# A change to a kernel

A Trainium2 kernel in raw Bass. Each change is traced through the code before it is run; then its result is given, and at the end why.

## The inputs

From the reference program:

~~~python
D_MODEL = 1024
BATCH = 1
SEQ = 512
DEPTH = 1
DEC_BATCH = 8
DEC_SEQ = 1
PAST_LEN = 2048
PAGE_SIZE = 128
D_MIX = 2 * D_MODEL
D_ATTN = D_MIX // 2
D_SSM = D_MIX - D_ATTN
MLA_HEADS = 8
QK_NOPE = 128
QK_ROPE = 64
V_HEAD = D_ATTN // MLA_HEADS
Q_RANK = 384
KV_RANK = 256
ROPE_THETA = 10000.0
SOFTMAX_SCALE = (QK_NOPE + QK_ROPE) ** -0.5
SSD_HEADDIM = 64
SSD_HEADS = D_SSM // SSD_HEADDIM
SSD_GROUPS = 2
HEADS_PER_GROUP = SSD_HEADS // SSD_GROUPS
D_STATE = 128
CONV_W = 4
CONV_DIM = D_SSM + 2 * SSD_GROUPS * D_STATE
CHUNK = 128
Q_BLOCK = 128
EPS = 1e-6
NEG_BIG = -1e30
SPLIT_POINTS = (Q_RANK,
                Q_RANK + KV_RANK,
                Q_RANK + KV_RANK + QK_ROPE,
                Q_RANK + KV_RANK + QK_ROPE + D_ATTN,
                Q_RANK + KV_RANK + QK_ROPE + D_ATTN + D_SSM,
                Q_RANK + KV_RANK + QK_ROPE + D_ATTN + D_SSM + CONV_DIM)
D_IN_PROJ = SPLIT_POINTS[-1] + SSD_HEADS
kernel_name = 'hymba_mla_ssd_decode_step'
~~~

The reference program's inputs, by name, type and shape:

~~~text
x_prompt: float32 [1, 512, 1024]
x_sample: float32 [8, 1, 1024]
cache_ckv: float32 [1, 160, 128, 256]
cache_krope: float32 [1, 160, 128, 64]
state_conv: float32 [1, 8, 3, 1536]
state_ssm: float32 [1, 8, 16, 64, 128]
page_table: int32 [8, 16]
norm_pre: float32 [1, 1024]
w_in: float32 [1, 1024, 4304]
q_a_norm: float32 [1, 384]
w_q_b: float32 [1, 384, 1536]
kv_a_norm: float32 [1, 256]
w_uk: float32 [1, 256, 8, 128]
w_uv: float32 [1, 256, 8, 128]
conv_w: float32 [1, 4, 1536]
conv_b: float32 [1, 1536]
dt_bias: float32 [1, 16]
a_log: float32 [1, 16]
d_skip: float32 [1, 16]
ssm_norm: float32 [1, 1024]
w_out: float32 [1, 2048, 1024]
norm_post: float32 [1, 1024]
~~~

## The kernel

This version passes the check below. Parts that the changes do not touch are left out, as marked.

~~~python
import concourse.bass as bass
from concourse import mybir
from contextlib import ExitStack
F = mybir.dt.float32
R = mybir.dt.float32r
I32 = mybir.dt.int32
ALU = mybir.AluOpType
ACT = mybir.ActivationFunctionType
AX = mybir.AxisListType
P = 128
D = 1024
NT, NB = 512, 8
# ... lines 13 to 17 left out
SH, HD, GR, NS = 16, 64, 2, 128
CH, NCH = 128, 4
XT = 12
# ... lines 21 to 26 left out
TILES = ([("qa", k) for k in range(3)] + [("c", k) for k in range(2)] + [("kd", 0)]
         + [("z", k) for k in range(4)] + [("x", k) for k in range(XT)] + [("z", k) for k in range(4, 16)])
# ... lines 29 to 32 left out
for _it in ITEMS:
    UNIT0.append(_u)
    _u += {"in": 2, "qb": 4, "out": _it[3] if _it[0] == "out" else 0}[_it[0]]
UNIT0.append(_u)
NIN_UNITS = UNIT0[NIN]
NSTEP = 2 * NPAGE
SLOT = [divmod(16 * 19 + 3 + 32 * n // 3, 16) for n in range(NSTEP)]
VSLOT = [divmod(min(16 * 19 + 32 * (n + 1) // 3 + 10, 16 * NIN - 1), 16) for n in range(NSTEP - 1)]
C_PRE, C_QA, C_KV, C_CW, C_CB, C_D, C_SN, C_PN = 0, 8, 11, 13, 61, 73, 81, 89
NCOL = 97
M_ID, M_ONE, M_TRI, M_MQ, M_ML = range(5)
T_E0, T_E1, T_RQ, T_RK = range(4)
NORM_TILES = [8, 3, 2, 4, 4, 16]
NORM_WIDTH = [D, QR, KVR, 512, 512, D]
SQ0 = [sum(NORM_TILES[:i]) for i in range(7)]
SUMS = [3, 2, 1, 0, 0, 12]
SUM0 = [sum(SUMS[:i]) for i in range(7)]
INV0 = [0, 2, 4, 6, 7, 8]
SHARE = 5
LAST = ((0, 4), (4, 7), (7, 8))
NOUT = 16
TOT0 = [0, 2, 4, 6, 6, 7]
RING = [("k", 0), ("k", 1)]
for _h in range(H):
# ... lines 57 to 63 stand in the diff
SSM_HIGH = {5: (0, 1), 6: (2, 3), 7: (4, 5, 6, 7)}
SSM_LOW = {5: (0, 1), 6: (2, 3), 7: (4, 5), 8: (6, 7)}
(X_KR, X_DT, X_AC, X_ACT, X_CK, X_RQ, X_QL, X_SELF) = (1, 2, 3, 4, 5, 6, 10, 11)
ZT = {}
XI = {}
for _i, _it in enumerate(ITEMS[:NIN]):
    if _it[0] == "in" and TILES[_it[1]][0] in "zx":
        (ZT if TILES[_it[1]][0] == "z" else XI)[TILES[_it[1]][1]] = _i
TB = TT * 4
A_, B_, C_, D_, K_ = 0, 16 * TB, 32 * TB, 44 * TB, 56 * TB
F_ = K_ + 4 * TB
G_ = F_ + 24576
H_ = G_ + 36864
def build(nc, a):
    ctx = ExitStack()
    BASE = (nc.sbuf_base + 63) // 64 * 64
    def at(name, shape, dt, off):
        return nc.alloc_sbuf_tensor_at(name, shape, dt, offset=BASE + off).ap()
    def sem(name):
        return ctx.enter_context(nc.semaphore(name))
    xw_hi = at("xw_hi", [P, KD, TT], R, A_)
    xw_lo = at("xw_lo", [P, KD, TT], R, A_ + 8 * TB)
    xdt = at("xdt", [P, NCH, D], F, A_)
    st = at("st", [P, NCH, D], F, A_ + 16384)
# ... lines 88 to 102 left out
    aexp = at("aexp", [P, SH], F, B_ + 11 * TB + 704)
    w_ukT = at("w_ukT", [P, H, KVR], F, B_ + 12 * TB)
    xbc = at("xbc", [P, XT, TT], F, C_)
# ... lines 106 to 113 left out
    q = at("q", [P, XT, TT], F, D_)
# ... lines 115 to 124 left out
    v = at("v", [P, NCH, H * VH], F, F_)
    pt = at("pt", [P, 1280], F, F_ + 16384)
    ea = at("ea", [P, 2, NT - CH], F, F_ + 21504)
    page = at("page", [P, 4, 4, 576], F, G_)
    dec = ([at(f"dec{k}", [P, NT], F, G_ + 24576 + 2048 * k) for k in range(4)]
           + [at("dec4", [P, NT], F, H_), at("dec5", [P, NT], F, H_ + 5 * TB)])
    cbt = at("cbt", [P, GR, NT], F, G_ + 16384)
    btok = at("btok", [P, NCH, GR, NS], F, G_ + 20480)
    stS = at("stS", [P, XT, 3, NB], F, H_ + TB)
    cvs = at("cvs", [P, 2, XT, NB], F, H_ + 5 * TB + 1024)
    kn = at("kn", [P, 2, NT], F, G_ + 10240)
    pr = at("pr", [P, 2, 1280], F, G_)
    w_uv = [at(f"w_uv{s}", [P, 2, 512], F, G_ + 4096 * s) for s in range(2)]
    w_uk = at("w_uk", [P, 2, 2, NOPE], F, G_ + 14336)
    xres_g = at("xres_g", [P, 7, TT], F, G_)
    r_pre = at("r_pre", [P, TT], F, H_)
    xres_u = at("xres_u", [P, TT], F, H_ + TB)
    u = [at("u0", [P, TT], F, H_ + TB), at("u1", [P, TT], F, H_ + 2 * TB)]
    sq = [at("sq0", [P, TT], F, H_ + 3 * TB), at("sq1", [P, TT], F, H_ + 4 * TB)]
    xdte = [at("xdte0", [P, 512], F, H_ + 3 * TB), at("xdte1", [P, 512], F, H_ + 4 * TB)]
    sqs = at("sqs", [P, TT], F, H_ + 5 * TB)
    psm = at("psm", [P, 2, P], F, H_ + 3 * TB)
    ptb = at("ptb", [P, 2, P], F, H_ + 4 * TB)
    o_lat = at("o_lat", [P, KVR], F, H_ + 5 * TB)
    o = H_ + 6 * TB
    small = {}
    for name, shape in (("cm", [P, 5, P]), ("cols", [P, NCOL]), ("rows", [P, 2, SH]), ("qlp", [P, 2, NB, 32]),
                        ("qrl", [P, NB, 32]), ("qru", [P, NB, 32]), ("ckbc", [P, 2, KVR]), ("olT", [P, 2, 2, P]),
                        ("xlast", [P, XT, 11]), ("dtt", [P, 80]), ("nacum", [P, 64]), ("toend", [P, 64]),
                        ("ealast", [P, 64]), ("nmh", [P, 2, NPAGE + 1]), ("alpha", [P, NSTEP]), ("rs", [P, NSTEP]), ("lsum", [P, 2]), ("epsc", [P, 1]), ("nmx", [P, 8]),
                        ("rsum", [P, 8])):
        n = 4
        for s in shape[1:]:
            n *= s
        small[name] = at(name, shape, F, o)
        if name == "cm":
            CM_ = o
        if name == "qlp":
            dxs = at("dxs", [P, 2, 8, NB], F, o)
        if name == "ckbc":
            yt = at("yt", [P, NT], F, o)
            prod = at("prod", [P, 4, NS], F, o)
        if name == "olT":
            gacc = at("gacc", [P, NT], F, o)
        if name == "qru":
            ys = at("ys", [P, 8, NB], F, o)
            gs = at("gs", [P, 8, NB], F, o + 256)
            gq = at("gq", [P, 8, NB], F, o + 512)
            zs = at("zs", [P, 8, NB], F, o + 512)
            gsum = at("gsum", [P, GR, NB], F, o + 768)
        o += (n + 31) // 32 * 32
    ptab = at("ptab", [1, NB * NPAGE], I32, o)
    o += 512
    assert BASE + o <= nc.sbuf_usable_end, (BASE + o, nc.sbuf_usable_end)
    cm, cols, rows, qlp, qrl, qru = (small[k] for k in ("cm", "cols", "rows", "qlp", "qrl", "qru"))
    ckbc, olT, xlast, dtt, nacum, toend, ealast = (small[k] for k in ("ckbc", "olT", "xlast", "dtt", "nacum", "toend", "ealast"))
    nmh, alpha, rs, lsum, epsc, nmx, rsum = (small[k] for k in ("nmh", "alpha", "rs", "lsum", "epsc", "nmx", "rsum"))
    ident_r = at("ident_r", [P, P], R, CM_ + 4 * P * M_MQ)
    mask_r = at("mask_r", [P, P], R, CM_ + 4 * P * M_ML)
    def col(c):
        return cols[:, c:c + 1]
    pm = ctx.enter_context(nc.psum_tensor("pm", [P, 4, 512], F))
    px = ctx.enter_context(nc.psum_tensor("px", [P, 4, 512], F))
    ac_dram = nc.dram_tensor("ac_dram", [NCH, SH, CH], F, kind="Internal").ap()
    ds_dram = nc.dram_tensor("ds_dram", [2, SH, NB], F, kind="Internal").ap()
    bc_dram = nc.dram_tensor("bc_dram", [4 * NB, NS], F, kind="Internal").ap()
    s_const = sem("const_loaded")
    s_x = [sem(f"x_loaded{k}") for k in range(4)]
    s_wl = [sem(f"w_loaded{s}") for s in range(4)]
    s_uk = sem("w_ukT_loaded")
    s_pt = sem("page_table_loaded")
    s_pl = [sem(f"page_loaded{s}") for s in range(4)]
    s_out = sem("stored")
    s_acd, s_dsd, s_bcd = sem("acum_in_dram"), sem("dts_in_dram"), sem("bc_in_dram")
    s_dx, s_sts = sem("dx_loaded"), sem("conv_state_loaded")
    s_ea, s_bcs = [sem(f"ea_loaded{s}") for s in range(2)], [sem(f"bcs_loaded{s}") for s in range(2)]
# ... lines 201 to 209 stand in the diff
    a_qhi, a_dt, a_silu, a_tap = sem("qn_hi_done"), sem("dt_exp_done"), sem("silu_done"), sem("conv_tap_done")
    a_prob, a_ptb, a_zs = sem("sample_prob_done"), sem("ptb_copied"), sem("z_silu_done")
    a_cvs, a_bct, a_cp, a_dx = sem("conv_sample_silu"), sem("bc_t_copied"), sem("b_cb_copied"), sem("dx_exp_done")
    a_ea, a_dec, a_h, a_mhi = sem("ea_done"), sem("decay_done"), sem("state_decayed"), sem("mix_hi_done")
    a_v, a_p, a_ring = sem("v_copied"), sem("probs_done"), sem("ring_read")
    v_xlo, v_wlo, v_r, v_ev = sem("xw_lo_done"), sem("w_lo_done"), sem("norm_factor_done"), sem("projection_out")
    v_sqb, v_fs = sem("square_part_summed"), sem("qa_out_scaled")
    v_wpart = sem("first_w_lo_parts")
    v_order, v_aux, v_qa, v_qlo, v_ck = sem("vector_order"), sem("aux_read"), sem("qa_scaled"), sem("qn_lo_done"), sem("ckv_done")
    v_rq, v_dt, v_conv, v_smx, v_ol = (sem("q_rope_done"), sem("dt_steps"), sem("conv_done"), sem("sample_max_done"),
                                       sem("o_lat_read"))
    v_cs, v_xdt, v_st, v_dm, v_y = sem("conv_sample_done"), sem("xdt_done"), sem("states_done"), sem("decay_cb_done"), sem("y_done")
    v_dot = sem("sample_dots_done")
    a_shi, v_h, v_dx = sem("ssm_hi_done"), sem("sample_states_done"), sem("sample_dx_done")
    v_mlo, v_zs, a_zh = sem("mix_lo_done"), sem("sample_gated_copied"), sem("sample_gated_high")
    v_os, v_m, v_rs, v_mix, v_fin = sem("o_sample_gated"), sem("max_done"), sem("row_sum_done"), sem("attn_gated"), sem("y_out_done")
    g_init, g_sq, g_last = sem("pool_init"), sem("squares_used"), sem("xlast_saved")
    g_acm, g_n, g_gate, g_order = sem("acum_masked"), sem("probs_normed"), sem("ssm_gated"), sem("pool_order")
    p_acc, p_half, p_ss, p_aux = sem("acc_full"), sem("out_first_half_used"), sem("square_totals"), sem("aux_full")
    p_sc, p_tr, p_pv, p_pn = sem("page_scored"), sem("prob_transposed"), sem("o_lat_transposed"), sem("page_values_done")
    v_upd = sem("o_lat_updated")
    v_scaled, g_scaled, g_fin = sem("out_scaled"), sem("last_out_scaled"), sem("last_out_done")
    p_tot, g_xe, v_gs, v_sn = sem("group_total"), sem("x_to_end_done"), sem("sample_gated"), sem("sample_normed")
# ... lines 233 to 244 left out
    def quads(s, b):
        return [SLOT_QUADS[s][b]] if b in SLOT_QUADS.get(s, ()) else []
# ... lines 247 to 260 left out
    def _(sp):
# ... lines 262 to 297 left out
        for i in range(NIN):
# ... lines 299 to 302 left out
            if i == 15:
                sp.wait_ge(v_dt, 5)
# ... lines 305 to 307 left out
            if i == 31:
                sp.wait_ge(a_silu, XT)
# ... lines 310 to 317 left out
        def load_acb(h):
            if h >= 6:
                sp.wait_ge(p_y, (h - 6) // 2 + 1)
            sp.dma_start(dec[h % 6].rearrange("p (c l) -> p c l", c=NCH),
                         ac_dram[:, h, :].partition_broadcast(P)).then_inc(s_acb[h % 6], 16)
        def load_ea(t):
            if t >= 2:
                sp.wait_ge(v_y, t - 1)
            for hh in range(2):
                sp.dma_start(ea[64 * hh:64 * hh + 64, t % 2, :].rearrange("p (c l) -> p c l", c=NCH - 1),
                             ac_dram[1:NCH, 2 * t + hh, :].partition_broadcast(64)).then_inc(s_ea[t % 2], 16)
# ... lines 329 to 340 left out
        def store_state(b):
            sp.wait_ge(v_h, 8 * b + 8)
            sp.dma_start(a["o_ssms"][b], hring[b]).then_inc(s_hs0 if b < 2 else s_hst, 16)
# ... lines 344 to 367 left out
        sp.wait_ge(g_last, XT)
        sp.dma_start(a["o_xlast"], xlast).then_inc(s_out, 16)
# ... lines 370 to 372 left out
        sp.wait_ge(v_st, 2 * NCH)
        sp.dma_start(a["o_ssm"], st[:, NCH - 1, :]).then_inc(s_ssm, 16)
# ... lines 375 to 377 left out
        sp.wait_ge(p_st, 2 * NCH)
# ... lines 379 to 400 left out
        sp.wait_ge(s_hs0, 32)
# ... lines 402 to 439 left out
    def _(act):
# ... lines 441 to 454 left out
        def square(inst, j, src):
# ... lines 456 to 459 left out
            if inst in (3, 4):
                t = n - SQ0[3]
                act.wait_ge(p_st, 2 * NCH)
# ... lines 463 to 478 left out
        def out_root(h):
            act.wait_ge(p_ss, 7 + h)
            act.activation(r_pre[:, halves[h]], px[:, h, 0:HALF], ACT.Sqrt, bias=epsc, scale=1.0 / D).then_inc(a_rt, 1)
        def root(inst, dst):
            for h in range(2):
                act.wait_ge(p_ss, (2 * inst if inst < 5 else 6) + h + 1)
                act.activation(dst[:, halves[h]], px[:, h, 0:HALF], ACT.Sqrt, bias=epsc, scale=1.0 / NORM_WIDTH[inst])\
                   .then_inc(a_rt, 1)
        def group_root(g, dst):
            act.wait_ge(p_ring, RING_AT["sum", g] + 1)
            act.activation(dst[:, 0:NT], pm[:, bank(("sum", g)), :], ACT.Sqrt, bias=epsc, scale=1.0 / NORM_WIDTH[3 + g])\
               .then_inc(a_ring, 1)
        def tap(t):
# ... lines 492 to 494 left out
            act.activation(u[t % 2][:, 0:NT], xbc[:, t, 0:NT], ACT.Copy, scale=col(C_CW + 4 * t + 3)).then_inc(a_tap, 1)
        def silu_x(t):
            act.wait_ge(v_conv, t + 1)
            act.wait_ge(g_last, t + 1)
            act.activation(xbc[:, t, 0:NT], u[t % 2][:, 0:NT], ACT.Silu, bias=col(C_CB + t)).then_inc(a_silu, 1)
# ... lines 500 to 507 left out
        def sample_exp(n):
            g, p = n // NPAGE, n % NPAGE
            act.wait_ge(v_smx, n + 1)
            act.activation(alpha[:, n:n + 1], nmh[:, g, p:p + 1], ACT.Exp, bias=nmh[:, g, p + 1:p + 2], scale=-1.0)\
# ... lines 512 to 514 left out
            act.activation(psm[:, n % 2, :], px[:, n % 2, 0:P], ACT.Exp, bias=nmh[:, g, p + 1:p + 2],
# ... lines 516 to 519 left out
        def x_high(k):
            act.wait_ge(s_x[k // 2], 16)
            act.activation(xw_hi[:, k, :], xraw[:, k, :], ACT.Copy, scale=col(C_PRE + k)).then_inc(a_xhi, 1)
# ... lines 523 to 539 left out
        for i in range(NIN):
# ... lines 541 to 557 left out
            if i == 6:
                root(2, r_kv)
                for k in range(3):
                    act.wait_ge(v_qa, k + 1)
                    act.activation(qn_hi[:, k, :], first[:, k, :], ACT.Copy, scale=col(C_QA + k)).then_inc(a_qhi, 1)
            if i == 10:
                act.wait_ge(v_dt, 1)
                act.activation(dtw[:, 3, :], dtw[:, 2, :], ACT.Exp).then_inc(a_dt, 1)
                act.wait_ge(s_rows, 16)
                act.activation(aexp, rows[:, 1, :], ACT.Exp).then_inc(a_dt, 1)
            if i == 11:
                act.wait_ge(s_const, 16)
                act.activation(mask_r, cm[:, M_MQ, :], ACT.Copy).then_inc(a_mask, 1)
                act.wait_ge(a_mask, 1)
                act.activation(ident_r, cm[:, M_ID, :], ACT.Copy).then_inc(a_mask, 1)
            if i == 12:
                act.wait_ge(v_dt, 4)
                act.activation(dtw[:, 3, 0:64], dtw[:, 1, 0:64], ACT.Exp).then_inc(a_dt, 1)
                act.activation(ealast, dtw[:, 2, 0:64], ACT.Exp).then_inc(a_dt, 1)
            if i == 17:
                for t in range(4):
                    silu_z(t)
            for t in range(1, XT + 2, 2):
                if i == XI[1] + t:
                    for k in (t - 3, t - 2):
                        if k >= 0:
                            silu_x(k)
                if i == XI[1] + t + 1:
                    for k in (t - 1, t):
                        if k < XT:
                            tap(k)
            if i in (ZT[7] + 1, ZT[11] + 1):
                for t in range(4, 8) if i == ZT[7] + 1 else range(8, 12):
                    silu_z(t)
                if i == ZT[11] + 1:
                    act.wait_ge(v_cs, 1)
                    act.wait_ge(g_last, XT)
                    act.activation(xbc[:, 0:8, NT:TT], cvs[:, 0, 0:8], ACT.Silu).then_inc(a_cvs, 1)
# ... lines 596 to 603 stand in the diff
            for t in range(4 * (n % 2), 4 * (n % 2) + 4):
                act.activation(hring[b][:, t, :], hring[b][:, t, :], ACT.Copy, scale=dxs[:, 1, t, b:b + 1]).then_inc(a_h, 1)
        def gated_square(t):
            act.wait_ge(g_gate, t + 1)
            square(3 + t // 4, t % 4, xbc[:, t, 0:NT])
        def exp_ea(t):
            act.wait_ge(s_ea[t % 2], 32 * (t // 2 + 1))
            act.activation(ea[:, t % 2, :], ea[:, t % 2, :], ACT.Exp).then_inc(a_ea, 1)
        def copy_v(n):
            act.wait_ge(p_v, n + 1)
            act.activation(v[:, n % 4, 512 * (n // 4):512 * (n // 4) + 512], pm[:, 2 + n % 2, :], ACT.Copy).then_inc(a_v, 1)
        def copy_k(h):
            act.wait_ge(p_ring, RING_AT["k", h] + 1)
            if h >= 2:
                act.wait_ge(p_s, 4 * (h - 1))
            act.activation(kn[:, h % 2, :], pm[:, bank(("k", h)), :], ACT.Copy).then_inc(a_ring, 1)
        def exps(h, b):
            n_ = 4 * h + b
            act.wait_ge(v_m, n_ + 1)
            if h >= 2:
                act.wait_ge(p_ring, RING_AT["t", h - 2, 3] + 1)
            i0, n, k = poff(b), P * (b + 1), 4 * (h % 2) + b
            act.activation(pr[:, h % 2, i0:i0 + n], px[:, n_ % 3, 0:n], ACT.Exp, bias=nmx[:, k:k + 1], accum_out=rsum[:, k:k + 1])\
               .then_inc(a_p, 1)
# ... lines 628 to 636 left out
        def ssm_high(t):
            act.wait_ge(g_gm, t + 1)
            act.activation(mix_hi[:, 8 + t, 0:NT], xbc[:, t, 0:NT], ACT.Copy, scale=col(C_SN + t)).then_inc(a_shi, 1)
# ... lines 640 to 654 left out
        act.activation(dxs[:, 1], dxs[:, 1], ACT.Exp).then_inc(a_dx, 1)
        copy_k(0)
        copy_k(1)
        for s in range(-1, H):
            h = s + 1
            for b in range(4):
                if h < H:
                    exps(h, b)
                if s >= 0 and b >= 2:
                    copy_pt(s, b - 2)
                if b == 1 and 1 <= s <= 4:
                    gated_square(2 * s - 2)
            if s < 0:
                act.wait_ge(v_zs, 1)
                act.activation(mix_hi[:, 0:H, NT:TT], zs, ACT.Copy).then_inc(a_zh, 1)
                decays(5)
                continue
            if s:
                mix_high(s - 1)
            if 1 <= s <= 3:
                exp_ea(2 * s)
                decays(4 * s + 2)
            if s + 2 < H:
                copy_k(s + 2)
            if 1 <= s <= 3:
# ... lines 680 to 686 stand in the diff
                gated_square(2 * s - 1)
            if 1 <= s <= 3:
                exp_ea(2 * s + 1)
            if 1 <= s <= 2:
                decays(4 * s + 4)
                decays(4 * s + 5)
            for t in SSM_HIGH.get(s, ()):
                ssm_high(t)
            if s in (3, 5):
                group_root(s // 2 - 1, (r_pre, sqs)[s // 2 - 1])
            if s in (5, 6):
                hi(NIN + s - 5)
        mix_high(H - 1)
        hi(NIN + 2)
        for i in range(NIN, len(ITEMS)):
            if i + 3 < len(ITEMS):
                hi(i + 3)
            for n in item_quads(i):
                state_decay(n)
            if ITEMS[i][3] == 1:
                act.wait_ge(p_acc, UNIT0[i + 1])
                out_square((i - NIN) // 2)
            if i == NIN + NOUT - 1:
                act.wait_ge(p_tot, 1)
                act.activation(r_pre[:, 0:GR * NB], px[:, 0, 0:GR * NB], ACT.Sqrt, bias=epsc, scale=1.0 / 512).then_inc(a_rt, 1)
# ... lines 712 to 717 left out
    def _(dve):
# ... lines 719 to 758 left out
        def rope_k():
# ... lines 760 to 768 left out
            link(dve.tensor_tensor(krz[0][0:64, :], sq[0][0:64, :], sq[1][0:64, :], ALU.add))
            link(dve.tensor_tensor(krz[1][64:128, :], sq[0][64:128, :], sq[1][64:128, :], ALU.add))
        def rope_q(r):
# ... lines 772 to 779 left out
            dve.tensor_tensor(q[:, 8 + r, :], q[:, 8 + r, :], sq[0], ALU.add).then_inc(v_rq, 1)
            dve.wait_ge(v_rq, r + 1)
        def conv(t):
            dve.wait_ge(a_tap, t + 1)
            b = u[t % 2]
            for s in range(1, 4):
                last = dve.scalar_tensor_tensor(b[:, s:NT], xbc[:, t, 0:NT - s], col(C_CW + 4 * t + 3 - s), b[:, s:NT],
                                                ALU.mult, ALU.add)
# ... lines 788 to 797 left out
        def sample_sum(n):
# ... lines 799 to 803 left out
            link(dve.scalar_tensor_tensor(own, own, alpha[:, n:n + 1], rs[:, n:n + 1], ALU.mult, ALU.add))
            dve.wait_ge(p_pn, n + 1)
            dve.scalar_tensor_tensor(ckbc[:, g, :], ckbc[:, g, :], alpha[:, n:n + 1], px[:, 3, 0:KVR], ALU.mult, ALU.add)\
               .then_inc(v_upd, 1)
            if n % NPAGE == NPAGE - 1:
                link(dve.reciprocal(nmx[:, 3:4], own))
                dve.wait_ge(v_upd, n + 1)
                dve.tensor_scalar(o_lat, ckbc[:, g, :], nmx[:, 3:4], None, ALU.mult).then_inc(v_ol, 1)
        def sample_out_t(g):
            dve.wait_ge(p_pv, g + 1)
            dve.tensor_copy(olT[:, :, g, :], px[:, 2, KVR:2 * KVR].rearrange("p (r n) -> p r n", r=2)).then_inc(v_ol, 1)
        taps = cols[:, C_CW:C_CW + 4 * XT].rearrange("p (t k) -> p t k", k=4)
        new = [P, XT, NB]
        def sample_conv():
# ... lines 818 to 820 left out
            for k in range(3):
                link(dve.tensor_tensor(cvs[:, 1], stS[:, :, k, :], taps[:, :, k:k + 1].to_broadcast(new), ALU.mult))
                link(dve.tensor_tensor(cvs[:, 0], cvs[:, 0], cvs[:, 1], ALU.add))
            dve.tensor_tensor(cvs[:, 0], cvs[:, 0], cols[:, C_CB:C_CB + XT].unsqueeze(2).to_broadcast(new), ALU.add)\
# ... lines 825 to 846 left out
        for j in range(1, 4):
            dve.wait_ge(a_sq, 4 + j + 1)
            last = dve.tensor_tensor(sqb[:, 0, :], sqb[:, 0, :], sqb[:, j, :], ALU.add)
# ... lines 850 to 852 left out
        for i in range(NIN):
# ... lines 854 to 879 left out
            if i == 10:
                dve.wait_ge(p_aux, X_DT)
                dve.wait_ge(s_rows, 16)
                dve.wait_ge(g_init, 7)
                bias4 = rows[:, 0:1, :].to_broadcast([P, NCH, SH])
                link(dve.tensor_tensor(dtw[:, 0, 0:64].rearrange("p (c h) -> p c h", c=NCH),
                                       px[:, 0, 0:64].rearrange("p (c h) -> p c h", c=NCH), bias4, ALU.add))
                dve.tensor_tensor(dtw[0:NB, 0, 64:80], px[0:NB, 0, 64:80], rows[0:NB, 0, :], ALU.add).then_inc(v_aux, 1)
                dve.wait_ge(v_aux, X_DT)
                link(dve.tensor_scalar(dtw[:, 1, :], dtw[:, 0, :], 0.0, None, ALU.max))
                dve.scalar_tensor_tensor(dtw[:, 2, :], dtw[:, 0, :], -1.0, dtw[:, 0, :], ALU.mult, ALU.min).then_inc(v_dt, 1)
            if i == 11:
                e, w, s1, s2, m = dtw[:, 3, :], dtw[:, 4, :], dtw[:, 5, :], dtw[:, 0, :], dtw[:, 1, :]
                dve.wait_ge(a_dt, 2)
                link(dve.tensor_scalar(w, e, 2.0, None, ALU.add))
                link(dve.reciprocal(w, w))
                link(dve.tensor_tensor(s1, e, w, ALU.mult))
                link(dve.tensor_tensor(s2, s1, s1, ALU.mult))
                link(dve.tensor_scalar(w, s2, 1.0 / 17, None, ALU.mult))
                for c in (15, 13, 11, 9, 7, 5, 3):
                    link(dve.scalar_tensor_tensor(w, w, 1.0 / c, s2, ALU.add, ALU.mult))
                link(dve.scalar_tensor_tensor(w, w, 1.0, s1, ALU.add, ALU.mult))
                link(dve.scalar_tensor_tensor(dtt, w, 2.0, m, ALU.mult, ALU.add))
                da = dtw[:, 5, :].rearrange("p (c h) -> p c h", c=5)
                dve.scalar_tensor_tensor(da, dtt.rearrange("p (c h) -> p c h", c=5), -1.0,
                                         aexp.unsqueeze(1).to_broadcast([P, 5, SH]), ALU.mult, ALU.mult).then_inc(v_dt, 1)
                dve.wait_ge(v_dt, 2)
            if i == 12:
                dve.wait_ge(p_aux, X_AC)
                link(dve.tensor_copy(dtw[:, 0, 0:64], px[:, 1, 0:64]))
                dve.tensor_scalar(nacum, px[:, 1, 0:64], -1.0, None, ALU.mult).then_inc(v_dt, 1)
                link(dve.tensor_tensor(dtw[:, 1, 0:64], px[:, 1, 64:128], dtw[:, 0, 0:64], ALU.subtract))
                dve.tensor_copy(dtw[:, 2, 0:64], px[:, 1, 64:128]).then_inc(v_aux, 1)
                link(dve.tensor_copy(dsample[:, 0:SH], dtt[0:NB, 64:80]))
                dve.wait_ge(v_aux, X_AC)
                dve.tensor_copy(dsample[:, SH:2 * SH], dtw[0:NB, 5, 64:80]).then_inc(v_dt, 1)
            if i == 13:
                dve.wait_ge(a_dt, 4)
                link(dve.tensor_copy(toend, dtw[:, 3, 0:64]))
                dve.wait_ge(p_aux, X_ACT)
                link(dve.tensor_copy(acT, px[0:64, 2, 0:P]))
                dve.tensor_copy(dsT, px[0:32, 2, P:P + NB]).then_inc(v_dt, 1)
                dve.tensor_copy(cktok, px[0:NB, 3, 0:KVR]).then_inc(v_aux, 1)
            if i == 14:
                dve.wait_ge(p_aux, X_CK)
                dve.tensor_copy(ckbc, px[:, 1, :].rearrange("p (g n) -> p g n", g=2)).then_inc(v_aux, 1)
            if i in (15, 16):
                rope_q(2 * (i - 15))
                rope_q(2 * (i - 15) + 1)
            if i == 17:
                dve.wait_ge(p_aux, X_QL)
                dve.wait_ge(g_init, 7)
                for r in range(2):
                    link(dve.tensor_copy(qlp[:, r, :, 0:H].rearrange("p b h -> p h b"),
                                         px[:, 0, 64 * r:64 * r + 64].rearrange("p (h b) -> p h b", h=H)))
                dup = px[:, 1, 0:64].rearrange("p (h b) -> p h b", h=H)
                link(dve.tensor_copy(qrl[0:64, :, 0:H].rearrange("p b h -> p h b"), dup[0:64]))
# ... lines 937 to 941 left out
            for t in range(XT):
                if i == XI[t | 1] + 2:
                    conv(t)
            if i == ZT[11] - 1:
                sample_conv()
        sample_sum(NSTEP - 1)
        sample_out_t(1)
        def head_wide(x, c, g):
            return x[:, SH * c + 8 * g:SH * c + 8 * g + 8].unsqueeze(2).to_broadcast([P, 8, HD])
        def wide(x):
            return x.rearrange("p (h e) -> p h e", e=HD)
        def scaled_x(n):
            c, g = n // 2, n % 2
            dve.wait_ge(p_x, n + 1)
            dve.tensor_tensor(wide(xdt[:, c, 512 * g:512 * g + 512]), wide(pm[:, n % 2, :]), head_wide(dtt, c, g), ALU.mult)\
               .then_inc(v_xdt, 1)
        def state(n):
            c, g = n // 2, n % 2
            cs = slice(512 * g, 512 * g + 512)
            if c:
                link(dve.tensor_tensor(wide(u[0][:, 0:512]), wide(st[:, c - 1, cs]), head_wide(ealast, c, g), ALU.mult))
            dve.wait_ge(p_st, n + 1)
            if c:
                dve.tensor_tensor(st[:, c, cs], u[0][:, 0:512], px[:, n % 2, :], ALU.add).then_inc(v_st, 1)
            else:
                dve.tensor_copy(st[:, c, cs], px[:, n % 2, :]).then_inc(v_st, 1)
# ... lines 968 to 974 stand in the diff
            link(dve.scalar_tensor_tensor(xbc[:, t, 0:NT], xbc[:, t, 0:NT], col(C_D + t), px[:, 3, :], ALU.mult, ALU.add))
            link(dve.tensor_tensor(yt[:, CH:NT], pm[:, 0, CH:NT], ea[:, t % 2, :], ALU.mult))
            dve.tensor_tensor(xbc[:, t, CH:NT], xbc[:, t, CH:NT], yt[:, CH:NT], ALU.add).then_inc(v_y, 1)
        def state_update(n):
            b, g = n // 2, n % 2
            if n == 0:
                dve.wait_ge(v_dx, 1)
            dve.wait_ge(s_bcs[b % 2], 16 * (b // 2 + 1))
            dve.wait_ge(a_h, 4 * n + 4)
            for t in range(4 * g, 4 * g + 4):
                dve.scalar_tensor_tensor(hring[b][:, t, :], bcs[b % 2][:, g, :], dxs[:, 0, t, b:b + 1], hring[b][:, t, :], ALU.mult, ALU.add).then_inc(v_h, 1)
        def dots(n):
            b, g = n // 2, n % 2
            state_update(n)
            dve.wait_ge(v_h, 4 * n + 4)
            link(dve.tensor_tensor(prod, hring[b][:, 4 * g:4 * g + 4, :], bcs[b % 2][:, 2 + g:3 + g, :].to_broadcast([P, 4, NS]), ALU.mult))
            dve.tensor_reduce(ys[:, 4 * g:4 * g + 4, b:b + 1], prod, AX.X, ALU.add).then_inc(v_dot, 4)
        def sample_gate():
            dve.wait_ge(v_dot, 8 * NB)
            link(dve.tensor_tensor(gs, xbc[:, 0:8, NT:TT], cols[:, C_D:C_D + 8].unsqueeze(2).to_broadcast([P, 8, NB]), ALU.mult))
            link(dve.tensor_tensor(gs, gs, ys, ALU.add))
            link(dve.tensor_tensor(gs, gs, z[:, 8:16, NT:TT], ALU.mult))
            link(dve.tensor_tensor(gq, gs, gs, ALU.mult))
            dve.tensor_reduce(gsum, gq.rearrange("p (g t) b -> p g b t", g=GR), AX.X, ALU.add).then_inc(v_gs, 1)
# ... lines 999 to 1018 left out
        def gated(h):
            b = u[h % 2]
            if h == 1:
                dve.wait_ge(s_bcd, 16)
            dve.wait_ge(p_o, 4 * h + 4)
            dve.tensor_tensor(b[:, 0:NT], pm[:, 3, :], z[:, h, 0:NT], ALU.mult).then_inc(v_mix, 1)
# ... lines 1025 to 1031 left out
        def masked_cb(g):
            dve.wait_ge(p_cb, g + 1)
            dve.tensor_tensor(cbt[:, g, :].rearrange("p (c l) -> p c l", c=NCH),
                              px[:, 2 + g, :].rearrange("p (c l) -> p c l", c=NCH),
                              cm[:, M_TRI:M_TRI + 1, :].to_broadcast([P, NCH, CH]), ALU.mult).then_inc(v_cb, 1)
        masked_cb(0)
        masked_cb(1)
        dve.wait_ge(v_cb, 2)
        for n in range(2 * NCH):
# ... lines 1041 to 1045 left out
        state(2 * NCH - 1)
# ... lines 1047 to 1057 left out
        for s in range(-1, H):
            h = s + 1
            for b in range(4):
                if h < H:
                    mask_max(h, b)
                if b == 0 and 2 <= s <= 3:
                    head(4 * s)
                    head(4 * s + 1)
                if b == 1 and 1 <= s <= 4:
                    y_pair(2 * s - 1)
                for n in quads(s, b):
                    dots(n)
                if h < H and b:
                    inverse_sum(h, b - 1)
            if h < H:
                inverse_sum(h, 3)
            if s < 0:
                continue
            if s in (4, 6):
                inverse(s // 2 + 1, (r_pre, sqs)[s // 2 - 2])
            if s:
                mix_low(s - 1)
            else:
                dve.wait_ge(a_zh, 1)
                dve.tensor_tensor(mixlo_a[:, 0:H, NT:TT], zs, mix_hi[:, 0:H, NT:TT].bitcast(F), ALU.subtract)
                head(5)
            if 1 <= s <= 3:
                head(4 * s + 2)
# ... lines 1086 to 1094 stand in the diff
            ssm_low(t)
        mix_low(H - 1)
        def finish_last(n):
            m0, m1 = LAST[n]
            x = outp[:, m0:m1, halves[1]]
            dve.wait_ge(v_ev, NIN_UNITS + 8 + m1)
            dve.tensor_tensor(x, x, r_pre[:, halves[1]].unsqueeze(1).to_broadcast([P, m1 - m0, HALF]), ALU.mult).then_inc(v_scaled, 1)
            dve.wait_ge(v_scaled, SHARE + n + 1)
            dve.tensor_tensor(x, x, xres_g[:, m0:m1, halves[1]] if m1 < 8 else xres_u[:, halves[1]].unsqueeze(1), ALU.add)\
               .then_inc(v_fin, 1)
        def finish(h, m):
            x = outp[:, m, halves[h]]
            dve.wait_ge(v_ev, NIN_UNITS + 8 * h + m + 1)
            dve.tensor_tensor(x, x, r_pre[:, halves[h]], ALU.mult).then_inc(v_scaled, 1)
        def residual(h, m):
            x = outp[:, m, halves[h]]
            dve.wait_ge(v_scaled, SHARE * h + m + 1)
            dve.tensor_tensor(x, x, (xres_g[:, m] if m < 7 else xres_u)[:, halves[h]], ALU.add).then_inc(v_fin, 1)
        lo(NIN + 2)
        for i in range(NIN, len(ITEMS)):
            if i + 3 < len(ITEMS):
                lo(i + 3)
            _, h, m, kk, _ = ITEMS[i]
            for n in item_quads(i - 1):
                dots(n)
# ... lines 1120 to 1138 left out
    def _(pool):
# ... lines 1140 to 1142 left out
        pool.memset(qrl, 0.0).then_inc(g_init, 1)
        pool.memset(qru, 0.0).then_inc(g_init, 1)
        pool.memset(dtw[:, 0, :], 0.0).then_inc(g_init, 1)
        for i in range(2):
            last = pool.memset(krz[i], 0.0)
            if i == 0:
                last.then_inc(g_order, 1)
        last.then_inc(g_init, 1)
        def total(inst):
            for j in range(SUMS[inst]):
                pool.wait_ge(a_sq, SQ0[inst] + j + 2)
                if j == 0 and inst:
                    pool.wait_ge(p_ss, 2 * inst if inst < 5 else 6)
                if SUM0[inst] + j:
                    pool.wait_ge(g_sq, SUM0[inst] + j)
                first_in = sq[SQ0[inst] % 2] if j == 0 else sqs
                pool.tensor_tensor(sqs, first_in, sq[(SQ0[inst] + j + 1) % 2], ALU.add).then_inc(g_sq, 1)
        for j in range(3):
            pool.wait_ge(a_sq, j + 2)
            if j:
                pool.wait_ge(g_sq, j)
            pool.tensor_tensor(sqs, sqa[:, 0, :] if j == 0 else sqs, sqa[:, j + 1, :], ALU.add).then_inc(g_sq, 1)
        for inst in range(1, 3):
            total(inst)
# ... lines 1167 to 1178 stand in the diff
            if n >= 2:
                pool.wait_ge(p_st, n - 1)
            pool.tensor_tensor(xdte[n % 2].rearrange("p (h e) -> p h e", e=HD),
# ... lines 1182 to 1190 stand in the diff
            k = 4 * (h % 2) + b
            pool.tensor_scalar(x, x, rsum[:, k:k + 1], 0.0, ALU.mult, ALU.add).then_inc(g_n, 1)
        def gate(t):
            pool.wait_ge(v_y, t + 1)
            pool.wait_ge(a_zs, 16)
            pool.tensor_tensor(xbc[:, t, 0:NT], xbc[:, t, 0:NT], z[:, 8 + t, 0:NT], ALU.mult).then_inc(g_gate, 1)
        def add_square(t):
            if t % 4 == 0:
                return
            pool.wait_ge(a_sq, SQ0[3] + t + 1)
            n = 3 * (t // 4) + t % 4 - 1
            if n == 3:
                pool.wait_ge(p_ring, RING_AT["sum", 0] + 1)
            if n:
                pool.wait_ge(g_sqg, n)
            pool.tensor_tensor(gacc, sq[SQ0[3] % 2][:, 0:NT] if t % 4 == 1 else gacc, sq[(SQ0[3] + t) % 2][:, 0:NT], ALU.add)\
                .then_inc(g_sqg, 1)
        def group_scale(t):
            pool.wait_ge(v_r, INV0[3 + t // 4] + 1)
# ... lines 1210 to 1218 stand in the diff
            for b in range(4):
                if h < H:
                    norm(h, b)
                if b == 1 and 1 <= s <= 4:
                    gate(2 * s - 1)
            if 1 <= s <= 4:
# ... lines 1225 to 1233 stand in the diff
                for t in GROUP_SCALE[s]:
                    group_scale(t)
        def out_add(h, j):
            hs = halves[h]
            pool.wait_ge(a_sq, SQ0[5] + 8 * h + j + 2)
            if j == 0:
                pool.wait_ge(p_ss, 6)
            pool.wait_ge(g_sq, SUM0[5] + 6 * h + j)
            pool.tensor_tensor(sqs[:, hs], sq[SQ0[5] % 2][:, hs] if j == 0 else sqs[:, hs],
                               sq[(SQ0[5] + j + 1) % 2][:, hs], ALU.add).then_inc(g_sq, 1)
        def out_finish(h, m):
            x, n = outp[:, m, halves[h]], (8 - SHARE) * h + m - SHARE
            if m == SHARE:
                pool.wait_ge(s_xr, 32)
                pool.wait_ge(v_r, INV0[5] + h + 1)
                pool.wait_ge(v_ev, NIN_UNITS + 8 * h + 8)
            pool.tensor_tensor(x, x, r_pre[:, halves[h]], ALU.mult).then_inc(g_scaled, 1)
            pool.wait_ge(g_scaled, n + 1)
            pool.tensor_tensor(x, x, (xres_g[:, m] if m < 7 else xres_u)[:, halves[h]], ALU.add).then_inc(g_fin, 1)
        for i in range(NIN, NIN + NOUT):
            m = (i - NIN) // 2
            if i % 2 and 1 <= m <= 6:
                out_add(0, m - 1)
# ... lines 1257 to 1261 left out
    def _(pe):
# ... lines 1263 to 1359 left out
        def extras(i):
# ... lines 1361 to 1371 left out
            if i == 10:
                pe.wait_ge(v_aux, X_KR)
                for c in range(NCH):
                    pe.transpose(px[:, 0, SH * c:SH * c + SH], first[0:SH, 5, CH * c:CH * c + CH], cm[0:SH, M_ID, 0:SH])
                pe.transpose(px[0:NB, 0, 64:80], first[0:SH, 5, NT:TT], cm[0:SH, M_ID, 0:SH]).then_inc(p_aux, 1)
            if i == 12:
                pe.wait_ge(v_dt, 2)
                pe.matmul(px[:, 1, 0:64], cm[:, M_TRI, :], dtw[:, 5, 0:64], start=True, stop=True)
                pe.matmul(px[:, 1, 64:128], cm[:, M_ONE, :], dtw[:, 5, 0:64], start=True, stop=True).then_inc(p_aux, 1)
            if i == 13:
                pe.wait_ge(v_dt, 4)
# ... lines 1383 to 1428 left out
        pe.wait_ge(a_silu, XT)
        for k in range(2):
            for c in range(2 * k, 2 * k + 2):
                for g in range(2):
                    last = pe.transpose(px[:, k, 256 * (c % 2) + P * g:256 * (c % 2) + P * g + P],
                                        xbc[:, 8 + g, CH * c:CH * c + CH], cm[:, M_ID, :])
            last.then_inc(p_b, 1)
        pe.wait_ge(v_ol, 4)
        for g in range(2):
            for c in range(NCH):
                cs = slice(CH * c, CH * c + CH)
                last = pe.matmul(px[:, 2 + g, cs], xbc[:, 8 + g, cs], xbc[:, 10 + g, cs], start=True, stop=True)
            last.then_inc(p_cb, 1)
        def xs_t(n):
# ... lines 1443 to 1446 left out
            for k in range(4):
                last = pe.transpose(pm[:, n % 2, P * k:P * k + P], xbc[:, 4 * g + k, CH * c:CH * c + CH], cm[:, M_ID, :])
# ... lines 1449 to 1464 left out
        def y_pair(t):
            g = t // 4
            pe.wait_ge(v_dm, 2 * t + 2)
            pe.wait_ge(v_st, 2 * NCH)
            pe.wait_ge(v_xdt, 2 * NCH)
            if t:
                pe.wait_ge(v_y, t)
            for c in range(NCH):
                for hh in range(2):
                    h = 2 * t + hh
                    pe.matmul(px[64 * hh:64 * hh + 64, 3, CH * c:CH * c + CH], xdt[:, c, HD * h:HD * h + HD],
                              dec[h % 6][:, CH * c:CH * c + CH], start=True, stop=True)
            for c in range(1, NCH):
                last = pe.matmul(pm[:, 0, CH * c:CH * c + CH], st[:, c - 1, P * t:P * t + P],
                                 xbc[:, 10 + g, CH * c:CH * c + CH], start=True, stop=True)
# ... lines 1480 to 1495 left out
        def scores(h):
            pe.wait_ge(a_ring, RING_AT["k", h] + 1)
            if h == 0:
                pe.wait_ge(a_mask, 2)
# ... lines 1500 to 1523 left out
        for n in range(2 * NCH):
            values_up(n)
            state(n)
            if n + 2 < 2 * NCH:
                xs_t(n + 2)
        pe.wait_ge(a_cvs, 2)
        pe.wait_ge(v_cb, 2)
        pe.transpose(px[0:32, 3, 0:P], cvs[:, 1, 8:12, :], cm[:, M_ID, :]).then_inc(p_bct, 1)
        pe.wait_ge(v_xdt, 2 * NCH)
# ... lines 1533 to 1536 left out
        for h in range(H):
            for r in range(2):
                last = pe.matmul(px[:, 3, 128 + NB * h:128 + NB * h + NB], w_uv[h // 4][:, r, VH * (h % 4):VH * (h % 4) + VH],
                                 olT[:, r, :, :].rearrange("p g (j k) -> p (g j) k", j=4)[:, :, h],
                                 start=r == 0, stop=r == 1)
        last.then_inc(p_os, 1)
        pe.wait_ge(v_st, 2 * NCH)
# ... lines 1544 to 1589 left out
def laid_out(x_prompt, x_sample, cache_ckv, cache_krope, state_conv, state_ssm, page_table, norm_pre, w_in,
# ... lines 1591 to 1599 left out
    o = np.cumsum([0, QR, KVR, ROPE, 1024, 1024, 1536, SH])
# ... lines 1601 to 1613 left out
    out["cols"] = np.concatenate(
        [columns(norm_pre[0]), columns(q_a_norm[0]), columns(kv_a_norm[0]),
         conv_w[0].reshape(4, XT, P).transpose(2, 1, 0).reshape(P, -1), columns(conv_b[0]),
         columns(np.repeat(d_skip[0], HD)), columns(ssm_norm[0]), columns(norm_post[0])], 1)
    out["rows"] = np.broadcast_to(np.stack([dt_bias[0], a_log[0]])[None], (P, 2, SH))
# ... lines 1619 to 1623 left out
    out["conv_state"] = state_conv[0].transpose(2, 1, 0).reshape(XT, P, 3, NB).transpose(1, 0, 2, 3)
# ... lines 1625 to 1651 left out
OUTS = {"o_y": (P, 8, TT), "o_ckv": (P, 2, TT), "o_kr": (ROPE, TT), "o_xlast": (P, XT, 11), "o_tail": (NB, 2, 1536),
        "o_ssm": (NS, D), "o_ssms": (NB, P, 8, NS)}
def kernel(**inputs):
# ... lines 1655 to 1670 left out
    ssm = got["o_ssm"].reshape(NS, SH, HD).transpose(1, 2, 0)
    ssms = got["o_ssms"].transpose(0, 2, 1, 3).reshape(NB, SH, HD, NS)
# ... lines 1673 to 1675 left out
~~~

## The check

Each version is built for the chip and then run in the instruction-level simulator with its race detector on. The run must end, and the outputs must be finite and agree with the reference within bounds. A version can fail by a data race, a semaphore race, a deadlock, NaN or inf, wrong values, a read of memory that it has not written, or a refusal by the build. The simulator fills memory that was never written with NaN and refuses most reads of bytes that still belong to an earlier tile.

## Change 1, to the kernel above

~~~diff
--- before.py
+++ after.py
@@ -57,7 +57,7 @@
     RING += [("t", _h, 0), ("t", _h, 1)] + ([("k", _h + 2)] if _h + 2 < H else []) + [("t", _h, 2), ("t", _h, 3)]
     RING += [("sum", _h // 2 - 1)] if _h in (3, 5) else []
 RING_AT = {use: n for n, use in enumerate(RING)}
-SLOT_QUADS = {1: {3: 0}, 2: {3: 1}, 3: {3: 2}, 4: {3: 3}, 5: {1: 4, 3: 5}, 6: {1: 6, 3: 7}, 7: {1: 8, 3: 9}}
+SLOT_QUADS = {1: {3: 0}, 2: {3: 1}, 3: {3: 2}, 4: {3: 3}, 5: {3: 4, 4: 5}, 6: {3: 6, 4: 7}, 7: {3: 8, 4: 9}}
 ITEM_QUADS = {NIN + 2 * n: 10 + n for n in range(6)}
 FIRST_NEEDS = {(NIN, 0): 13, (NIN, 6): 14, (NIN, 7): 15, (NIN + 1, 7): 16}
 GROUP_SCALE = {4: (0, 1), 5: (2, 3), 6: (4, 5), 7: (6, 7)}
@@ -201,9 +201,9 @@
     s_ssm, s_xr, s_cv = sem("final_state_stored"), sem("x_reloaded"), sem("conv_tail_stored")
     s_acb = [sem(f"acb_loaded{s}") for s in range(6)]
     s_hl, s_hst = [sem(f"state_loaded{s}") for s in range(NB)], sem("state_stored")
+    s_hs0 = sem("early_states_stored")
+    a_mask = sem("mask_rounded")
     v_cb = sem("cb_masked")
-    a_mask = sem("mask_rounded")
-    s_hs0 = sem("early_states_stored")
     s_ukl = [sem(f"w_uk_loaded{s}") for s in range(2)]
     s_kv = [sem(f"w_uv_loaded{s}") for s in range(2)]
     a_xhi, a_whi, a_sq, a_rt = sem("xw_hi_done"), sem("w_hi_done"), sem("squares_done"), sem("roots_done")
@@ -596,8 +596,11 @@
                     act.activation(cvs[:, 1], cvs[:, 0], ACT.Silu).then_inc(a_cvs, 1)
         copy_ptb(NSTEP - 1)
         def decays(h):
-            act.wait_ge(g_acm, h + 1)
-            act.activation(dec[h % 6], dec[h % 6], ACT.Exp).then_inc(a_dec, 1)
+            act.wait_ge(s_acb[h % 6], 16 * (h // 6 + 1))
+            for c in range(NCH):
+                last = act.activation(dec[h % 6][:, CH * c:CH * c + CH], dec[h % 6][:, CH * c:CH * c + CH], ACT.Exp,
+                                      bias=nacum[:, SH * c + h:SH * c + h + 1])
+            last.then_inc(a_dec, 1)
         def state_decay(n):
             b = n // 2
             act.wait_ge(s_hl[b], 16)
@@ -680,7 +683,7 @@
                 decays(4 * s + 3)
             copy_pt(s, 2)
             copy_pt(s, 3)
-            for b in range(4):
+            for b in range(5):
                 for n in quads(s + 1, b):
                     state_decay(n)
             if 1 <= s <= 4:
@@ -968,7 +971,7 @@
             dve.wait_ge(v_st, n + 1)
         def head(h):
             dve.wait_ge(a_dec, h + 1)
-            dve.tensor_tensor(dec[h % 6], dec[h % 6], cbt[:, h // 8, :], ALU.mult).then_inc(v_dm, 1)
+            dve.scalar_tensor_tensor(dec[h % 6], dec[h % 6], 3e38, cbt[:, h // 8, :], ALU.min, ALU.mult).then_inc(v_dm, 1)
         def y_pair(t):
             dve.wait_ge(p_y, t + 1)
             dve.wait_ge(a_ea, t + 1)
@@ -1086,9 +1089,11 @@
                 head(4 * s + 3)
             if s <= 3:
                 y_pair(2 * s)
+            gated(s)
+            for n in quads(s, 4):
+                dots(n)
             for t in SSM_LOW.get(s, ()):
                 ssm_low(t)
-            gated(s)
             if s in (5, 6):
                 lo(NIN + s - 5)
         for t in SSM_LOW[8]:
@@ -1167,12 +1172,6 @@
         for t in range(XT):
             pool.wait_ge(v_ev, UNIT0[XI[t]] + 2)
             pool.tensor_copy(xlast[:, t, :], xbc[:, t, NT - 3:TT]).then_inc(g_last, 1)
-        def masked(h):
-            pool.wait_ge(s_acb[h % 6], 16 * (h // 6 + 1))
-            for c in range(NCH):
-                x = dec[h % 6][:, CH * c:CH * c + CH]
-                last = pool.tensor_scalar(x, x, nacum[:, SH * c + h:SH * c + h + 1], 0.0, ALU.add, ALU.min)
-            last.then_inc(g_acm, 1)
         for n in range(2 * NCH):
             c, g = n // 2, n % 2
             pool.wait_ge(v_xdt, n + 1)
@@ -1182,9 +1181,6 @@
                                xdt[:, c, 512 * g:512 * g + 512].rearrange("p (h e) -> p h e", e=HD),
                                toend[:, SH * c + 8 * g:SH * c + 8 * g + 8].unsqueeze(2).to_broadcast([P, 8, HD]),
                                ALU.mult).then_inc(g_xe, 1)
-            if 1 <= n <= 5:
-                masked(n - 1)
-        masked(5)
         def norm(h, b):
             pool.wait_ge(v_rs, 4 * h + b + 1)
             x = pr[:, h % 2, poff(b):poff(b) + P * (b + 1)]
@@ -1210,9 +1206,6 @@
             pool.tensor_tensor(xbc[:, t, 0:NT], xbc[:, t, 0:NT], (r_pre, sqs)[t // 4][:, 0:NT], ALU.mult).then_inc(g_gm, 1)
         for s in range(-1, H):
             h = s + 1
-            if 1 <= s <= 3:
-                masked(4 * s + 2)
-                masked(4 * s + 3)
             if s == 7:
                 for t in GROUP_SCALE[s]:
                     group_scale(t)
@@ -1225,9 +1218,6 @@
                 add_square(2 * s - 2)
             if 0 <= s <= 3:
                 gate(2 * s)
-            if 1 <= s <= 2:
-                masked(4 * s + 4)
-                masked(4 * s + 5)
             if 1 <= s <= 4:
                 add_square(2 * s - 1)
             if 4 <= s <= 6:
~~~

### Trace

1. Hunks in order.
 - `SLOT_QUADS`: slots 5, 6, 7 move their quads from positions (1, 3) to (3, 4).
 - Semaphore declarations `s_hs0`, `a_mask`: reordered only.
 - ACT `decays`: waits `s_acb[h % 6]` instead of `g_acm`; four Exp per head over 128 columns each, bias from `nacum`.
 - ACT `state_decay` loop: `range(5)`.
 - DVE `head`: clamps `dec` at 3e38, then multiplies by `cbt`.
 - DVE tail of a slot: `gated(s)` moves ahead of `ssm_low`; `quads(s, 4)` dots come between them.
 - Pool: `masked` and all its calls are removed.

2. Slots. Passing order on DVE: s=5 dots 4, 5; s=6 dots 6, 7; s=7 dots 8, 9. New order: at s=5, b=3 gives dots(4), and dots(5) follows `gated(5)`; at s=7, dots(8) at b=3 and dots(9) after `gated(7)`. The numbers still rise 0..9, then 10.. from `ITEM_QUADS`. `dots(n)` waits `v_h >= 4n+4`, and each quad adds 4, so the counts hold. ACT runs `for b in range(5)` with `quads(s + 1, b)`: at s=4 it issues state_decay(4) and (5), adding 8 to `a_h`, reaching 24. dots(5) waits `a_h >= 4*5+4 = 24`. A loop left at `range(4)` would have starved it; this one is extended.

3. Can late dots deadlock? dots(5) now follows `gated(5)`, which waits `p_o >= 24`. That needs ACT's probability copies of head 5, made in ACT's iteration s=5. ACT has no printed wait there on `v_h` or `v_dot`; `state_decay` waits only `s_hl[b]`. ACT's `hi(NIN)` at the end of s=5 precedes copy_pt(6), which feeds `gated(6)` and so dots(7). A cycle would need the weight load for NIN to wait on dots(7). Those SP lines are left out; nothing printed forms a cycle. The printed store `store_state(b)` waits `v_h >= 8b+8`, a count merely reached later.

4. `gated(s)` before `ssm_low(t)`. `gated` writes `u[h % 2]` and reads `pm[:, 3]` and `z[:, h]`. `ssm_low` is left out; its high half reads `xbc[:, t]` after `g_gm` and writes `mix_hi[:, 8 + t]`. `gated` produces `v_mix` and waits only `p_o`, plus `s_bcd` at h=1, so moving it earlier removes no wait from it. Dots write `hring`, `prod` and `ys`. `prod` shares its offset with `yt`, whose last user is y_pair(7) at s=4, b=1; dots(5) comes later still on DVE, after linked operations. No clash appears in the printed lines.

5. Exp input arrival. `load_acb(h)` loads `dec[h % 6]` and adds 16. For h=0..5 ACT waits 16, for 6..11 it waits 32, for 12..15 it waits 48. Can a reload's increments fill an earlier wait? Reload of h=6 waits `p_y >= 1`; PE's y_pair(0) waits `v_dm >= 2`, DVE's heads wait `a_dec`, and that follows ACT's wait of 16. So only one load per semaphore is pending when ACT waits. This also orders the DMA overwrite after ACT's in-place work and PE's read.

6. Who writes `nacum` before ACT reads it? At i=12 DVE does `tensor_scalar(nacum, ...).then_inc(v_dt, 1)`, the third increment; the fourth comes with `dsample`. ACT at i=12 does `act.wait_ge(v_dt, 4)`, so all four increments have arrived. ACT runs `decays` after the NIN loop. `nacum` has its own entry in `small`, with no alias printed on it. The write is closed by that wait.

7. Operand legality. `nacum[:, SH*c+h : +1]` is [128,1] fp32 in SBUF, a per-partition bias, which the Trainium skill's ScalarE page allows; for c=3, h=15 the column is 63 of 64. The slice `CH*c:CH*c+CH` ends at 512. The affine gives acum_l − acum_s, the old sum without the upper clamp.

8. One increment for four Exps: does `last.then_inc(a_dec, 1)` cover the first three? The slices are disjoint, with no dependence among the four. The Trainium skill's PSUM page states that ScalarE's queue is strict FIFO and that engine-attached updates fire on completion. So the fourth completion follows the other three. `head(h)` waits `a_dec >= h+1`, still one count per head.

9. Values without min(·, 0). For l >= s the exponent is a sum of negative steps, so Exp is at most about 1 as before. For l < s the exponent is positive; up to 127 steps of dt·exp(a_log) could pass about 88 and Exp give +inf. The data that decides this is not printed. `head` then does `min(dec, 3e38)`: +inf becomes 3e38, representable in fp32. Next it multiplies by `cbt`.

10. Is `cbt` exactly zero there? `masked_cb` multiplies by `cm[:, M_TRI]` per chunk. The cumulative matmul uses TRI as stationary operand, out[m] = sum over k of TRI[k, m]·x[k], so TRI[s, l] is 1 for s <= l and 0 for s > l. `dec` has s on partitions and l free, the same orientation. 3e38·0 = 0, so inf·0 never occurs and PE gets zeros. ALU.min on +inf with a finite operand is finite. Any inf lives only in `dec`, between Exp and `head`; no other printed instruction reads it in between. The stated rule requires finite outputs.

11. Removed Pool waits: `s_acb` only. Did later Pool work lean on them? xdte n=0 and n=1 ran before any `masked`, and later ones wait `v_xdt` and `p_st`. `norm` waits `v_rs`, `gate` waits `v_y`. `gacc` overlays `olT`: the first add_square(1) waits `a_sq`, which goes through gated_square, `g_gate`, `v_y` and `p_y`; PE's y_pair comes after the `p_os` matmuls that read `olT`. `g_acm` has no remaining printed waiter.

12. `dec4` shares bytes with `r_pre` and `dec5` with `sqs`. The SP-side waits guarding the loads are unchanged, and ACT touches `dec` only after the load lands. group_root(0) at s=3 comes after decays(10) on ACT itself; the PE read of `dec4` by y_pair(5) was never guarded by Pool's `masked(10)`, which preceded it.

13. Weighing. No certain fault was found. The riskiest new access is the unclamped Exp into `dec`, possibly inf; `ALU.min` with 3e38 followed by an exactly zero mask closes it for the outputs. The remaining doubt is an objection to an intermediate inf, then left-out SP waits on the later dots. The forecast is a pass.

Verdict before the run: it passes the check (chance of passing: 66 in 100).

### Result

The version produced NaN or inf.

~~~text
NonfiniteError: dt.float32@dec5_113_set:[[512, 128], [1, 128]]_acted has 867 nonfinite elements, 5.291748046875%
~~~

## Trying a fix

Steps 9 and 13 named this fault: an unclamped Exp slice of `dec5` holds 867 nonfinite elements, 5.29% of 128x128, before `head` can clamp. The clamp must precede Exp: exp(-Relu(acum_s - acum_l)) supplies it on ScalarE, with `nacum` storing the positive sum.

~~~diff
--- before.py
+++ after.py
@@ -599,7 +599,8 @@
             act.wait_ge(s_acb[h % 6], 16 * (h // 6 + 1))
             for c in range(NCH):
-                last = act.activation(dec[h % 6][:, CH * c:CH * c + CH], dec[h % 6][:, CH * c:CH * c + CH], ACT.Exp,
-                                      bias=nacum[:, SH * c + h:SH * c + h + 1])
-            last.then_inc(a_dec, 1)
+                act.activation(dec[h % 6][:, CH * c:CH * c + CH], dec[h % 6][:, CH * c:CH * c + CH], ACT.Relu,
+                               bias=nacum[:, SH * c + h:SH * c + h + 1], scale=-1.0).then_inc(g_acm, 1)
+            act.wait_ge(g_acm, NCH * (h + 1))
+            act.activation(dec[h % 6], dec[h % 6], ACT.Exp, scale=-1.0).then_inc(a_dec, 1)
         def state_decay(n):
             b = n // 2
@@ -911,5 +912,5 @@
                 dve.wait_ge(p_aux, X_AC)
                 link(dve.tensor_copy(dtw[:, 0, 0:64], px[:, 1, 0:64]))
-                dve.tensor_scalar(nacum, px[:, 1, 0:64], -1.0, None, ALU.mult).then_inc(v_dt, 1)
+                dve.tensor_scalar(nacum, px[:, 1, 0:64], 1.0, None, ALU.mult).then_inc(v_dt, 1)
                 link(dve.tensor_tensor(dtw[:, 1, 0:64], px[:, 1, 64:128], dtw[:, 0, 0:64], ALU.subtract))
                 dve.tensor_copy(dtw[:, 2, 0:64], px[:, 1, 64:128]).then_inc(v_aux, 1)
~~~

Relu gives a nonnegative finite value, so Exp with scale -1.0 stays at most about 1, as with the old min against 0. Four `g_acm` increments per head and a wait for `NCH * (h + 1)` order the in-place read, provided heads 0 to 4 are called in rising order. The sign flip would be wrong if a left-out line reads `nacum`. The moved dots could still hide a second fault; a pass is likelier than not. Chance of passing: 77 in 100.

The patched version passed the check.

The pass confirms that clamping before Exp removes the nonfinite intermediate, and that the `g_acm` counts and the moved dots hold in the simulator; the patched version was not run on a chip. The patch cures the fault and keeps the masking off Pool. It gives up the four Exps that took the subtraction as their bias: four Relu and a `g_acm` wait now precede one Exp. The try's "positive sum" is wrong: `dtw[:, 5]` is `dtt` times -1.0 times `aexp`, so the cumulative sum is never positive, and `nacum` now holds it unnegated, where before it held its negation. The formula with Relu is right for that sign. The 3e38 clamp in `head` is redundant. No hunk was tested alone.

## Why change 1 failed

The run shows the rule that decides: an activation result has to be finite even in an intermediate. The check asks for finite outputs, but its list of failures names "NaN or inf" without limiting it to outputs. Before the change, Pool's `ALU.add, ALU.min` with 0.0 kept each exponent at or below 0.

For a chip the code points to the checker only: `ALU.min` should make inf finite and the zero of `M_TRI` in `cbt` should remove it. This was not run.

The trace in hindsight. Step 9 saw the overflow, and step 10 closed it with "Any inf lives only in `dec`" and "The stated rule requires finite outputs". That assumed that only final outputs are inspected, although the check lists "NaN or inf" as a failure of its own. Step 13 even listed "an objection to an intermediate inf" and still forecast a pass.

The input magnitudes are not printed, as step 9 said. But the change itself adds a 3e38 clamp after Exp, which has little purpose unless Exp is expected to overflow, and the removed line had kept every exponent at or below 0. Those two lines were enough to favour a failure by NaN or inf.

Step 10's arithmetic on min and the zero mask is sound as an argument about final values. Step 8's single increment on the last of four activations was not tested by the pass: the patched version increments `g_acm` on each Relu and `a_dec` on one Exp. The slot and `a_h` counts of step 2 recount correctly, but its aside about `range(4)` does not hold for dots(5): on the printed lines state_decay(6), in ACT's iteration s=5, would still bring `a_h` to 24, so dots(5) would run on a quad that was never decayed, and only a later quad would starve.

To carry over. When a change moves a clamp from before an Exp to after it, test the Exp's own output for overflow at positions masked later. Under a check that inspects intermediates, a later clamp or zero mask does not save it.
